# A change to a kernel

A Trainium2 kernel in raw Bass. Each change is traced through the code before it is run; then its result is given, and at the end why.

## The inputs

From the reference program:

~~~python
D_MODEL = 1024
BATCH = 1
SEQ = 256
DEPTH = 2
N_HEADS = 8
HEAD_DIM = 64
QK_WIDTH = 2 * N_HEADS * HEAD_DIM
V_WIDTH = N_HEADS * 2 * HEAD_DIM
Q_BLOCK = 128
ATTN_SCALE = HEAD_DIM ** -0.5
CONV_WIDTH = 31
D_FF = 3584
N_EXPERTS = 8
TOP_K = 2
PLE_DIM = 256
N_EVEN = (DEPTH + 1) // 2
N_ODD = DEPTH // 2
NORM_EPS = 1e-6
LN_EPS = 1e-5
kernel_name = 'hybrid_diffattn_conformer_moe_ple'
~~~

The reference program's inputs, by name, type and shape:

~~~text
x: float32 [1, 256, 1024]
p: float32 [2, 1, 256, 256]
mix_norm_g: float32 [2, 1024]
ffn_norm_g: float32 [2, 1024]
attn_w_qkv: float32 [1, 1024, 3072]
attn_w_o: float32 [1, 1024, 1024]
attn_g_q: float32 [1, 2, 64]
attn_g_k: float32 [1, 2, 64]
attn_lam_q1: float32 [1, 64]
attn_lam_k1: float32 [1, 64]
attn_lam_q2: float32 [1, 64]
attn_lam_k2: float32 [1, 64]
attn_g_sub: float32 [1, 128]
conv_w_pw1: float32 [1, 1024, 2048]
conv_b_pw1: float32 [1, 2048]
conv_w_dw: float32 [1, 31, 1024]
conv_b_dw: float32 [1, 1024]
conv_ln_g: float32 [1, 1024]
conv_ln_b: float32 [1, 1024]
conv_w_pw2: float32 [1, 1024, 1024]
conv_b_pw2: float32 [1, 1024]
ffn_w_gate: float32 [1, 1024, 3584]
ffn_w_up: float32 [1, 1024, 3584]
ffn_w_down: float32 [1, 3584, 1024]
moe_w_router: float32 [1, 1024, 8]
moe_b_router: float32 [1, 8]
moe_w_gate: float32 [1, 8, 1024, 3584]
moe_w_up: float32 [1, 8, 1024, 3584]
moe_w_down: float32 [1, 8, 3584, 1024]
ple_w_proj: float32 [2, 256, 1024]
ple_norm_g: float32 [2, 1024]
ple_gate_norm_g: float32 [2, 1024]
ple_w_gate: float32 [2, 1024, 1024]
~~~

## The kernel

This version passes the check below. Parts that the changes do not touch are left out, as marked.

~~~python
from contextlib import ExitStack
import concourse.bass as bass
from concourse import mybir
F32 = mybir.dt.float32
F32R = mybir.dt.float32r
I32 = mybir.dt.int32
ACT = mybir.ActivationFunctionType
ALU = mybir.AluOpType
AX = mybir.AxisListType.X
P = 128
CW = 512
UNIT = 2 * CW
# ... lines 13 to 15 left out
CG = 32
RING = 14
SPLIT = 4
def program(nc, x, p, mix_norm_g, ffn_norm_g, attn_w_qkv, attn_w_o, attn_g_q, attn_g_k,
# ... lines 20 to 24 left out
    _, S, D = x.shape
    T = S // P
    KT = D // P
    FF = ffn_w_gate.shape[2]
    STEPS = FF // CW
# ... lines 30 to 32 left out
    TAPS = conv_w_dw.shape[1]
    NQKV = attn_w_qkv.shape[2] // CW
    NO = D // CW
    LIGHT = P // 2
# ... lines 37 to 39 left out
    EXTRA = P // 4
# ... lines 41 to 52 left out
    U_FFN = U_WO + 4 * NO
    JOB = 3 * STEPS * 4
    U_PROJ0 = U_FFN + JOB - 4
# ... lines 56 to 64 stand in the diff
    wpw1, wpw2 = conv_w_pw1[0], conv_w_pw2[0]
    with ExitStack() as ctx:
        def sb(name, shape, dt=F32, to=ctx):
# ... lines 68 to 74 stand in the diff
        ident = sb("identity", [P, P])
        iota = sb("iota", [P, P])
        ones = sb("ones", [P, P])
        vecs = sb("column_vectors", [P, 96])
        small = sb("small", [P, 160])
        rbias = sb("router_bias", [P, NE])
# ... lines 81 to 89 stand in the diff
            ("lambda_vectors", [P, 4, HD], F32), ("stacked_identity", [P, CG], F32))
# ... lines 91 to 97 stand in the diff
        ahi, alo = overlay(("act_hi", [P, KT, S], F32R), ("act_lo", [P, KT, S], F32R))
        prob, amix, amixT, ident_r, mask_r = overlay(("prob", [P, 3, 2, 3 * P], F32), ("mixed_prob", [P, 2, 3 * P], F32),
# ... lines 100 to 106 left out
        sg, hid, hThi, hTlo, ysb, sel, selg, selT = overlay(
            ("silu_gate", [P, T, CW], F32), ("hidden", [P, T, CW], F32),
            ("hidden_T_hi", [P, T, CW], F32R), ("hidden_T_lo", [P, T, CW], F32R),
            ("expert_out", [P, D], F32), ("one_hot", [P, T, P], F32),
            ("one_hot_gated", [P, T, P], F32), ("one_hot_gated_T", [P, S], F32))
        _, hTf, _, selgl, _, hidl, sell = overlay(
            ("before_hidden_T", [P, 2 * T * CW], F32), ("hidden_T", [P, 4, P], F32),
# ... lines 114 to 120 stand in the diff
        sg_row, hid_row, hThi_row, hTlo_row = row_of(sg), row_of(hid), row_of(hThi), row_of(hTlo)
        cT, cy, csq = overlay(("conv_in_T", [P, KT, TAPS + S], F32), ("conv_out_T", [P, KT, S], F32),
                              ("conv_square", [P, KT, S], F32))
        emb, _, sgm, gbc, pThi, pTlo = overlay(
            ("embedding", [P, T, D], F32), ("beside_hidden_T", [P, D], F32), ("gate_sigmoid", [P, T, CW], F32),
# ... lines 126 to 135 stand in the diff
        def w4(b):
            at = W4_AT + b % 4 * TAPG * P
            return shared[:, at:at + TAPG * P].rearrange("p (k n) -> p k n", k=TAPG)
        ps = ctx.enter_context(nc.psum_tensor("psum", [P, 8, CW], F32))
# ... lines 140 to 154 left out
        piece_in = [sem(f"piece_in{i}") for i in range(RING)]
        hi_done = sem("hi_done")
        lo_done = sem("lo_done")
        unit_used = sem("unit_used")
# ... lines 159 to 164 left out
        g_in = sem("g_in")
# ... lines 166 to 176 left out
        x_half = sem("x_half")
# ... lines 178 to 184 left out
        alo_done = sem("alo_done")
# ... lines 186 to 208 left out
        pT_ready = sem("pT_ready")
        pThi_done = sem("pThi_done")
        pTlo_done = sem("pTlo_done")
        e_sq = sem("e_sq")
        e_std = sem("e_std")
        e_done = sem("e_done")
# ... lines 215 to 238 left out
        hf_done = sem("h_rows_done")
        sel_done = sem("one_hot_done")
        rows_ready = sem("gathered_rows_ready")
# ... lines 242 to 267 left out
        y_done = sem("y_done")
        sc_ready = sem("scatter_ready")
        sc_done = sem("scatter_added")
        scl_ready = sem("extra_scatter_ready")
        scl_done = sem("extra_scatter_added")
# ... lines 273 to 278 stand in the diff
            if s == 3:
                return slice(f * P, (f + 1) * P)
            at = f // 2 * 2 * P
            return slice(at + f % 2, at + 2 * P, 2)
        def after(n, per, j):
            return n if j is None else j * per + n
# ... lines 285 to 292 left out
        BGATE = [0, 16, 48, 64]
        BUP = [8, 24, 56, 68]
        BDOWN = [32, 40, 72, 80]
        HALF = BGATE[2]
# ... lines 297 to 300 left out
            def to(self, n):
                while self.next < n:
                    self.one(self.next, self.j)
                    self.next += 1
# ... lines 305 to 315 left out
        def raw(u):
            return ring[:, (u // 2) % RING, (u % 2) * UNIT:(u % 2 + 1) * UNIT]
# ... lines 318 to 325 left out
        def _(sp):
            def load(piece, src, j, kt=4):
                slot = piece % RING
                if piece >= RING:
                    sp.wait_ge(lo_done, after(2 * (piece - RING) + 2, JOB, j))
                dst = ring[:, slot, :].rearrange("p (t n) -> p t n", t=kt)
                sp.dma_start(dst, src).then_inc(piece_in[slot], 16)
# ... lines 333 to 336 left out
            def feed_forward(first, wg, wu, wd, j=None, proj=None):
                def rows(at, s):
# ... lines 339 to 369 left out
            def rows(at, wd, s, j):
# ... lines 371 to 374 left out
            def expert(first, wg, wu, wd, j=None):
                for s in range(3):
                    wide(first + GATE[s] // 2, wg, s, j)
                    if s:
                        rows(first + DOWN[s - 1] // 2, wd, s - 1, j)
                    wide(first + UP[s] // 2, wu, s, j)
                columns(first + GATE[3] // 2, wg, STEPS - 1, j)
                columns(first + UP[3] // 2, wu, STEPS - 1, j)
                rows(first + DOWN[2] // 2, wd, 2, j)
                rows(first + DOWN[3] // 2, wd, 3, j)
            def big_half(h, wg, wu, wd):
                first, j = U_MOE // 2, 1 + h
# ... lines 387 to 403 left out
            sp.wait_ge(consts_in, 16 * N_CONSTS)
# ... lines 405 to 408 left out
            feed_forward(U_FFN // 2, ffn_w_gate[0], ffn_w_up[0], ffn_w_down[0],
                         proj=ple_w_proj[0])
            for c in range(NO):
                columns((U_GATE0 + 4 * c) // 2, ple_w_gate[0], c)
            for i, c in enumerate((0, 2, 1, 3)):
# ... lines 414 to 419 stand in the diff
            def weights_of(column):
                e = sp.snap(sp.value_load(jtab[0:1, column], min_val=0, max_val=NE - 1))
                return [w[0, bass.ds(e, 1), :, :].rearrange("a k n -> (a k) n")
                        for w in (moe_w_gate, moe_w_up, moe_w_down)]
            big = weights_of(slice(1, 2))
            big_half(0, *big)
            expert((U_MOE + HALF) // 2, *weights_of(slice(2, 3)), 1)
# ... lines 427 to 434 stand in the diff
                for t in range(T):
                    sp.wait_ge(out_ready, T * c + t + 1)
                    sp.dma_start(out[0, t * P:(t + 1) * P, c * CW:(c + 1) * CW],
                                 xres[:, t, c * CW:(c + 1) * CW]).then_inc(stored, 16)
            sp.wait_ge(stored, 16 * NO * T)
        @block.gpsimd
        def _(pool):
# ... lines 442 to 453 left out
            for i, src in enumerate((attn_lam_q1, attn_lam_k1, attn_lam_q2, attn_lam_k2)):
                pool.dma_start(lamv[:, i, :], src.broadcast_to([P, HD])).then_inc(late_in, 16)
            pool.dma_start(wr[:, :, :], moe_w_router[0].rearrange("(t p) e -> p t e", p=P)).then_inc(late_in, 16)
            pool.dma_start(rbias[:, :], moe_b_router.broadcast_to([P, NE])).then_inc(late_in, 16)
# ... lines 458 to 474 stand in the diff
                pe.wait_ge(lo_done, after(u + 1, JOB, j))
            def three(dst, ahi_, alo_, bhi_, blo_, first, last, **kw):
                pe.matmul(dst, ahi_, bhi_, start=first, stop=False, **kw)
                pe.matmul(dst, ahi_, blo_, start=False, stop=False, **kw)
                return pe.matmul(dst, alo_, bhi_, start=False, stop=last, **kw)
            def linear_unit(u, i, banks, tiles, j=None, ah=ahi, al=alo):
                wait_unit(u, j)
                s = u % SPLIT
                for k in range(2):
                    kt = 2 * i + k
                    cols = slice(k * CW, (k + 1) * CW)
                    for t in range(tiles):
                        rows = slice(t * P, (t + 1) * P)
# ... lines 488 to 490 left out
            def linear_tiles(first, banks, j):
                for t in range(T):
                    rows = slice(t * P, (t + 1) * P)
# ... lines 494 to 515 left out
            def x_transpose(update, half, banks=4):
                pe.wait_ge(x_half, 2 * (update - 1) + half + 1)
                transpose_half(xres, half, banks)
            def linear(u0, c0, chunks, stage, update=None):
                for c in range(chunks):
                    if c0 + c >= 2:
                        pe.wait_ge(chunk_free, c0 + c - 1)
                    for i in range(4):
# ... lines 524 to 529 stand in the diff
                pe.wait_ge(h_done, after(n, STEPS, i))
# ... lines 531 to 535 left out
            def down(u, n, s, tiles, j, i, side=lambda place: None):
                pe.wait_ge(hTlo_done, after(n, STEPS, i))
# ... lines 538 to 655 left out
            def p_transpose(i, bank):
                pe.wait_ge(p_in, 32 + 16 * i)
                for k in range(2):
                    for t in range(T):
# ... lines 660 to 680 stand in the diff
                    pe.wait_ge(alo_done, 8 + 2)
                    p_transpose(0, 4)
# ... lines 683 to 694 stand in the diff
            def gate(u_gate, stage, j, late, banks=4, last=False):
                for c in range(NO):
                    if last and c == NO - 1:
                        linear_tiles(u_gate + 4 * c, banks + 2 * c, j)
                        break
                    for n in range(4):
                        if c == 0:
                            pe.wait_ge(alo_done, 4 * stage + max(n, 1) + 1)
# ... lines 703 to 736 left out
            for ch in range(KT):
# ... lines 738 to 741 left out
                for k in range(TAPG):
                    for g in range(4):
                        rows = slice(g * CG, (g + 1) * CG)
# ... lines 745 to 750 left out
            for b in range(KT):
                pe.wait_ge(csq_done, b // 2 + 1)
# ... lines 753 to 761 stand in the diff
                        last = pe.matmul(ps[:, 0, 2 * t * NE:2 * (t + 1) * NE], a[:, kt, rows], wr2[:, kt, :],
# ... lines 763 to 768 stand in the diff
            pe.matmul(ps[:, 1, NE:2 * NE], ones[:, :], m[:, 0, :], start=False, stop=True,
# ... lines 770 to 773 left out
            def gather_rows(slots, bank):
                if slots == LIGHT:
                    for t in range(T):
                        for half in range(2):
                            last = pe.matmul(ps[half * LIGHT:(half + 1) * LIGHT, bank, :], sel[:, t, 0:LIGHT],
                                             hrow[:, t, half * CW:(half + 1) * CW], start=t == 0, stop=t == T - 1)
                    last.then_inc(rows_ready, 2)
                else:
                    for half in range(2):
                        for t in range(T):
                            last = pe.matmul(ps[:, bank + half, :], sel[:, t, :], hrow[:, t, half * CW:(half + 1) * CW],
                                             start=t == 0, stop=t == T - 1)
                        last.then_inc(rows_ready, 1)
            def gather_transpose(slots, bank, n, j):
                for half in range(1 if slots == LIGHT else 2):
                    pe.wait_ge(rows_done, after(n + (2 if slots == LIGHT else half + 1), 2, j))
                    for k in range(4):
# ... lines 791 to 800 stand in the diff
                for t in range(T):
                    last = pe.transpose(ps[:, bank, t * P:(t + 1) * P], selg[:, t, :], ident[:, :])
                last.then_inc(selT_ready, 1)
            def next_rows(j, slots, bank=6):
                pe.wait_ge(selT_done, j + 1)
                pe.wait_ge(sel_done, j + 2)
                gather_rows(slots, bank)
# ... lines 808 to 815 stand in the diff
                    return GROUPS + BETWEEN + n if between else after(GROUPS + n, GROUPS, j)
                def wait_raw(u):
                    slot = (u // 2) % RING
                    pe.wait_ge(piece_in[slot],
# ... lines 820 to 834 left out
                def light_linear(unit, s, bank, middle=None):
                    for i in range(UNITS[s]):
# ... lines 837 to 842 left out
                        if s == 0 and unit == GATE[0] and i == 3 and pair is not None:
# ... lines 844 to 848 left out
                            pe.sem_inc(unit_used, JOB)
# ... lines 850 to 854 left out
                def light_down(s):
                    pe.wait_ge(ghThi_done, step(s + 1))
                    per = UNITS[s] // 2
# ... lines 858 to 868 stand in the diff
                    pe.wait_ge(gsilu_done, step(s))
                    if s == 2 and (last_job or between):
                        pe.wait_ge(selT_done, done + 1)
                    light_linear(GATE[s], s, 0, s - 1 if s else None)
                    if s == 0:
                        pe.wait_ge(sc_done, 4 * done + 4)
# ... lines 875 to 880 stand in the diff
                    next_rows(j, P)
                light_down(2)
                light_transpose(3)
                if not (last_job or between):
                    gather_transpose(P, 6, 2, j)
                light_down(3)
                pe.wait_ge(y_done, 2 * done + 2)
# ... lines 888 to 892 left out
            def small_job(j):
# ... lines 894 to 916 left out
                def small_down(s):
                    pe.wait_ge(ghTlo_done, step(s + 1))
                    for kt in range(UNITS[s]):
# ... lines 920 to 922 left out
                        rows = slice(kt * P, (kt + 1) * P)
# ... lines 924 to 941 left out
            def big_half(h):
# ... lines 943 to 1012 left out
                def down_section(s):
                    pe.wait_ge(ghTlo_done, GROUPS + seen + s + 1)
                    def main(kt):
                        rows = slice(kt * P, (kt + 1) * P)
# ... lines 1017 to 1082 left out
            def big_extra_scatter():
                pe.wait_ge(yl_done, 1)
                pe.wait_ge(y_done, 6)
                for half in range(2):
# ... lines 1087 to 1093 stand in the diff
            big_extra_scatter()
            pe.wait_ge(tab_done, 1)
            pairs, last = job_counts(pe)
# ... lines 1097 to 1107 stand in the diff
        @block.scalar
        def _(act):
            def split_hi(u, j):
                act.wait_ge(piece_in[(u // 2) % RING],
                            after(16 * (u // 2 // RING + 1), 16 * (JOB // 2 // RING), j))
                if u >= SPLIT:
                    act.wait_ge(unit_used, after(u - SPLIT + 1, JOB, j))
                act.activation(whi[:, u % SPLIT, :], raw(u), ACT.Copy).then_inc(hi_done, 1)
            split = Splitter(split_hi)
            own = Order(act, act_seq)
            rows = [(V_MIX, mix_norm_g, 16), (V_FFN, ffn_norm_g, 16), (V_PLEG, ple_gate_norm_g, 16),
                    (V_BPW1, conv_b_pw1, 16), (V_BDW, conv_b_dw, 8), (V_LNG, conv_ln_g, 8),
                    (V_LNB, conv_ln_b, 8)]
            for at, src, n in rows:
                act.dma_start(kT[at:at + n, 0, 0:P], src.rearrange("l (c n) -> (l c) n", n=P)
                              ).then_inc(consts_in, 16)
# ... lines 1124 to 1133 stand in the diff
                act.activation(std, ssum, ACT.Sqrt, bias=eps, scale=1.0 / D).then_inc(std_done, 1)
            def hi_half(tp, half, gain, banks=4):
# ... lines 1136 to 1161 left out
            for c in range(NQKV):
                q = U_QKV + 4 * c + 3
                pair = ps[:, 2 * (c % 2):2 * (c % 2) + 2, :]
# ... lines 1165 to 1251 left out
            act.wait_ge(pT_ready, 1)
            act.activation(pThi[:, :, :], ps[:, 4, :].rearrange("p (k n) -> p k n", k=2),
                           ACT.Copy).then_inc(pThi_done, 1)
# ... lines 1255 to 1262 stand in the diff
                                         ACT.Square, accum_out=hsq[:, t:t + 1])
                own.step(ins)
                act.activation(hstd[:, 0:2], hsq[:, 0:2], ACT.Sqrt, bias=eps, scale=1.0 / D).then_inc(e_std, 1)
            def gate_sigmoid(i, c, q, j, banks=4):
# ... lines 1267 to 1269 left out
                for t in range(T):
                    if by_tile and t == 0:
                        act.wait_ge(tile_done, 1)
                    elif by_tile or t == 0:
                        act.wait_ge(unit_used, after(q + 1, JOB, j))
# ... lines 1275 to 1278 left out
            square_half(2, 0)
            hi_half(12, 0, vec(V_PLEG))
            split.to(q + 4)
            square_half(2, 1)
# ... lines 1283 to 1289 stand in the diff
            split.to(q + 4)
            gate_sigmoid(0, 0, q, None)
            split.to(q + 6)
            square_half(3, 0)
# ... lines 1294 to 1329 left out
            for b in range(4):
                act.wait_ge(cent_done, b + 1)
                act.activation(csq[:, 2 * b:2 * b + 2, :], cy[:, 2 * b:2 * b + 2, :],
                               ACT.Square).then_inc(csq_done, 1)
            act.wait_ge(var_ready, 1)
            act.activation(xn[:, 0, CW:CW + S], ps[:, 3, 0:S], ACT.Sqrt, bias=lneps,
                           scale=1.0 / D).then_inc(cstd_done, 1)
            for b in range(KT):
                act.wait_ge(cn_done, b // 2 + 1)
                act.activation(csq[:, b, :], cy[:, b, :], ACT.Silu, bias=vecs[:, V_LNB + b:V_LNB + b + 1],
                               scale=vecs[:, V_LNG + b:V_LNG + b + 1]).then_inc(cs_done, 1)
# ... lines 1341 to 1350 stand in the diff
            act.activation(small[:, 140:142], small[:, 138:140], ACT.Exp).then_inc(r_step, 1)
            def gather_hi(n, j):
                for b in range(2):
                    act.wait_ge(xe_ready, after(n + b + 1, 2, j))
                    act.activation(xehi[:, 4 * b:4 * b + 4, :],
                                   ps[:, 6 + b, :].rearrange("p (k n) -> p k n", k=4),
                                   ACT.Copy).then_inc(xehi_done, 1)
            def rows_copy(slots, bank, n, j):
                if slots == LIGHT:
                    act.wait_ge(rows_ready, after(n + 2, 2, j))
                    act.activation(rows_g[:, 0, :], ps[:, bank, :], ACT.Copy).then_inc(rows_done, 2)
                else:
                    for half in range(2):
                        act.wait_ge(rows_ready, after(n + half + 1, 2, j))
                        act.activation(rows_g[:, half, :], ps[:, bank + half, :], ACT.Copy).then_inc(rows_done, 1)
            def gather_light(n, j, bank=7, last_alone=False):
                act.wait_ge(xe_ready, after(n + 2, 2, j))
# ... lines 1368 to 1379 stand in the diff
                def hidden_T(s):
                    act.wait_ge(ghT_ready, step(s + 1))
                    n = UNITS[s] // 2
                    act.activation(hTf[:, 0:n, :], ps[:, 2, 0:n * P].rearrange("p (f n) -> p f n", f=n),
                                   ACT.Copy).then_inc(ghThi_done, 1)
                act.sem_inc(hi_done, JOB)
                for s in range(GROUPS):
                    if s:
                        hidden_T(s - 1)
                    cols = UNITS[s] * HW // 4
                    act.wait_ge(lo_done, after(first + GATE[s] + UNITS[s], JOB, unit_job))
                    act.wait_ge(gh_done, step(s))
                    act.activation(sg_row[:, 0:cols], ps[:, 0, 0:cols], ACT.Silu).then_inc(gsilu_done, 1)
                    if s == 1:
                        act.wait_ge(selT_ready, done + 1)
                        act.activation(selT[:, :], ps[:, 2 if last_job else 6, 0:S], ACT.Copy).then_inc(selT_done, 1)
                if not (last_job or between):
                    rows_copy(P, 6, 2, j)
# ... lines 1398 to 1403 stand in the diff
                act.wait_ge(lo_done, after(first + JOB, JOB, unit_job))
                act.activation(ysb[:, 0:CW], ps[:, 3, :], ACT.Copy).then_inc(y_done, 2)
                if not last_job:
                    split.to(split.next + 2)
# ... lines 1408 to 1438 left out
            def big_half(h):
# ... lines 1440 to 1483 left out
                rows_copy(LIGHT, 1, 2, 1 + h)
                split.to(U_MOE + BDOWN[two] + 4)
                small_hi(two)
                extra_T(two)
# ... lines 1488 to 1494 stand in the diff
            act.wait_ge(unit_used, U_MOE + 3 * JOB)
            for half in range(2):
                act.activation(ysb[:, half * CW:(half + 1) * CW], ps[:, 4 + half, :],
                               ACT.Copy).then_inc(y_done, 1)
            act.wait_ge(tab_done, 1)
            pairs, last = job_counts(act)
# ... lines 1501 to 1519 stand in the diff
            for c in range(NO):
                split.to(U_END)
                gate_sigmoid(1, c, U_GATE1 + 4 * c + 3, last, 0)
        @block.vector
        def _(dve):
            def split_lo(u, j):
                dve.wait_ge(hi_done, after(u + 1, JOB, j))
                dve.tensor_tensor(wlo[:, u % SPLIT, :], raw(u), whi[:, u % SPLIT, :].bitcast(F32),
# ... lines 1528 to 1536 stand in the diff
                dve.wait_ge(ssq_a, 2 * r)
# ... lines 1538 to 1580 left out
            for c in range(NQKV):
                q = U_QKV + 4 * c + 3
                pair = ps[:, 2 * (c % 2):2 * (c % 2) + 2, :]
# ... lines 1584 to 1676 left out
            def feed_forward(u0, n0, j, job):
# ... lines 1678 to 1703 left out
                dve.wait_ge(unit_used, after(u, JOB, j))
# ... lines 1705 to 1708 left out
            dve.wait_ge(pThi_done, 1)
            dve.tensor_tensor(pTlo[:, :, :], ps[:, 4, :].rearrange("p (k n) -> p k n", k=2),
# ... lines 1711 to 1717 stand in the diff
                    dve.wait_ge(g_in, 32)
                for t in range(T):
                    n = own.add(dve.scalar_tensor_tensor(
                        emb[:, t, :], ps[:, banks + 2 * t:banks + 2 * t + 2, :].rearrange("p b n -> p (b n)"),
# ... lines 1722 to 1728 stand in the diff
                    own.step(dve.tensor_tensor(emb[:, t, cols], emb[:, t, cols], sgm[:, t, :], ALU.mult))
                    if t == T - 1:
                        dve.sem_inc(chunk_free, 1)
                    ins = dve.tensor_tensor(xres[:, t, cols], xres[:, t, cols], emb[:, t, cols], ALU.add)
                    if i:
                        ins.then_inc(out_ready, 1)
                    else:
                        n = own.add(ins)
                if not i:
                    own.wait(n)
                    dve.sem_inc(x_half, 1)
                    dve.wait_ge(x_half, 2 * (r - 1) + c + 1)
# ... lines 1741 to 1813 left out
            for b in range(4):
                pair = cy[:, 2 * b:2 * b + 2, :]
# ... lines 1816 to 1822 left out
            for b in range(4):
                dve.wait_ge(ahi_done, 20 + b + 1)
                dve.tensor_tensor(alo[:, 2 * b:2 * b + 2, :], csq[:, 2 * b:2 * b + 2, :],
                                  ahi[:, 2 * b:2 * b + 2, :].bitcast(F32), ALU.subtract).then_inc(alo_done, 1)
# ... lines 1827 to 1831 left out
            q = U_PW2 + 3
            split.to(q + 4)
            add_half(0, q, 0, 4)
# ... lines 1835 to 1841 stand in the diff
            square_half(4, 1)
            lo_half(6, 1, vec(V_FFN + KT))
            root(4)
            dve.wait_ge(g_in, 16)
            for t in range(T):
                dve.scalar_tensor_tensor(hrow[:, t, :], xres[:, t, :], rstd[:, t:t + 1], ysb[:, :],
                                         ALU.mult, ALU.mult).then_inc(hf_done, 1)
# ... lines 1849 to 1909 left out
            keymax, entries, over, pairs, need = (few[:, i:i + 1] for i in range(5))
# ... lines 1911 to 1974 left out
            for i, (_, dst) in enumerate(rows_of):
                n = own.add(dve.reduce_sum(dst, grid(1 + i), AX))
            own.wait(n)
            n = own.add(dve.tensor_scalar(jpos[:, :, 1:NCOL], jpos[:, :, 1:NCOL], -FAR, None, ALU.add))
# ... lines 1979 to 1984 stand in the diff
                    dve.tensor_tensor(xelo[:, 4 * b:4 * b + 4, :],
                                      ps[:, 6 + b, :].rearrange("p (k n) -> p k n", k=4),
                                      xehi[:, 4 * b:4 * b + 4, :].bitcast(F32),
                                      ALU.subtract).then_inc(xelo_done, 1)
            dve.sem_inc(sc_done, 4)
            dve.sem_inc(gh_done, GROUPS)
            dve.sem_inc(ghTlo_done, GROUPS)
# ... lines 1992 to 1994 left out
            def scatter_add(j, banks):
                for k in range(4):
                    half, t = (k % 2, k // 2) if banks[0] in (1, 4) else (k // 2, k % 2)
                    dve.wait_ge(sc_ready, 4 * j + k + 1)
# ... lines 1999 to 2005 stand in the diff
                dve.sem_inc(ghTlo_done, GROUPS)
                for s in range(GROUPS):
                    cols = UNITS[s] * HW // 4
                    dve.wait_ge(gsilu_done, step(s + 1))
                    dve.wait_ge(lo_done, after(first + UP[s] + UNITS[s], JOB, unit_job))
                    dve.wait_ge(ghT_ready, step(s))
                    dve.tensor_tensor(hid_row[:, 0:cols], sg_row[:, 0:cols], ps[:, 1, 0:cols],
                                      ALU.mult).then_inc(gh_done, 1)
                    if s == 2:
                        following()
                if gathered is not None:
                    gather_lo(gathered)
                if not between:
                    dve.wait_ge(lo_done, after(first + JOB, JOB, unit_job))
# ... lines 2020 to 2092 left out
            def big_extra_scatter():
# ... lines 2094 to 2096 left out
                for q in range(NQ):
                    rows = slice(q * EXTRA, (q + 1) * EXTRA)
# ... lines 2099 to 2126 left out
            pairs, last = job_counts(dve)
            with dve.Fori(0, pairs) as i:
# ... lines 2129 to 2132 left out
                split.j, split.next = 2 * i + 4, U_MOE
                split.to(U_MOE + 2)
                scatter_add(j, (4, 5, 3, 2))
# ... lines 2136 to 2146 stand in the diff
                dve.wait_ge(sc_ready, 4 * last + (2 * half + 2))
                cols = xres[:, :, half * CW:(half + 1) * CW]
                dve.tensor_tensor(cols, cols, ps[:, 2 * half:2 * half + 2, :], ALU.add).then_inc(x_half, 1)
            split.next = U_GATE1
            for half in range(2):
                split.to(U_GATE1 + half + 1)
                lo_half(7, half, vec(V_PLEG + KT), 0)
# ... lines 2154 to 2165 stand in the diff
          "conv_w_pw2", "conv_b_pw2", "ffn_w_gate", "ffn_w_up", "ffn_w_down",
          "moe_w_router", "moe_b_router", "moe_w_gate", "moe_w_up", "moe_w_down",
          "ple_w_proj", "ple_norm_g", "ple_gate_norm_g", "ple_w_gate"]
# ... lines 2169 to 2182 left out
~~~

## The check

Each version is built for the chip and then run in the instruction-level simulator with its race detector on. The run must end, and the outputs must be finite and agree with the reference within bounds. A version can fail by a data race, a semaphore race, a deadlock, NaN or inf, wrong values, a read of memory that it has not written, or a refusal by the build. The simulator fills memory that was never written with NaN and refuses most reads of bytes that still belong to an earlier tile.

## Change 1, to the kernel above

~~~diff
--- before.py
+++ after.py
@@ -56,9 +56,9 @@
     U_GATE0 = U_FFN + JOB + 2
     U_PW1 = U_GATE0 + 4 * NO
     U_PW2 = U_PW1 + 16
-    U_MOE = U_PW2 + 4 * NO
-    U_PROJ1 = U_MOE
-    U_GATE1 = U_PROJ1 + 2 + JOB
+    U_PROJ1 = U_PW2 + 4 * NO
+    U_MOE = U_PROJ1 + 2
+    U_GATE1 = U_MOE + JOB
     U_END = U_GATE1 + 4 * NO
     C_QKV, C_WO, C_GATE0, C_PW1, C_PW2, C_GATE1 = 0, 6, 8, 10, 14, 16
     wqkv, wo = attn_w_qkv[0], attn_w_o[0]
@@ -68,7 +68,11 @@
             return to.enter_context(nc.sbuf_tensor(name, shape, dt))
         def sem(name):
             return ctx.enter_context(nc.semaphore(name))
+        def overlay(*specs):
+            with ExitStack() as phase:
+                return [sb(name, shape, dt, phase) for name, shape, dt in specs]
         ring = sb("weight_ring", [P, RING, 2 * UNIT])
+        emb1, = overlay(("embedding_1", [P, T, D], F32))
         whi = sb("weight_hi", [P, SPLIT, UNIT], F32R)
         wlo = sb("weight_lo", [P, SPLIT, UNIT], F32R)
         xres = sb("residual", [P, T, D])
@@ -81,9 +85,6 @@
         jpos = sb("job_positions", [P, T, NCOL])
         jgate = sb("job_gates", [P, T, NCOL])
         jtab = sb("job_table", [1, NCOL + 2], I32)
-        def overlay(*specs):
-            with ExitStack() as phase:
-                return [sb(name, shape, dt, phase) for name, shape, dt in specs]
         taps, mask, upper, wr, wr2, lamv, ident4 = overlay(
             ("conv_taps", [P, KT * TAPG * 4], F32), ("causal_mask", [P, P], F32), ("strict_upper", [P, P], F32),
             ("router_raw", [P, KT, NE], F32), ("router_hi_lo", [P, KT, 2 * NE], F32R),
@@ -91,7 +92,6 @@
         xel, sgl, hTl, selTl = overlay(
             ("extra_act", [P, KT, EXTRA], F32), ("extra_silu", [P, HW], F32), ("extra_hidden_T", [P, 2, P], F32),
             ("extra_one_hot_T", [P, S], F32))
-        pnat1, pTlo1 = overlay(("p_rows_1", [P, T, 2 * P], F32), ("p_T_lo_1", [P, 2, S], F32R))
         sb("late_region", [P, 2 * HW + KT * EXTRA + S])
         hrow, = overlay(("h_rows", [P, T, D], F32))
         xn = sb("normed", [P, T, D])
@@ -114,7 +114,8 @@
             ("between", [P, 2 * T * CW - 4 * P + CW], F32), ("extra_one_hot_gated", [P, T, P], F32),
             ("behind", [P, CW - T * P + 2 * T * P + S], F32),
             ("extra_hidden", [P, HW], F32), ("extra_one_hot", [P, T, EXTRA], F32))
-        _, pThi1 = overlay(("before_p_T_hi_1", [P, 2 * T * CW + 4 * P], F32), ("p_T_hi_1", [P, 2, S], F32R))
+        _, pT1, pnat1 = overlay(("before_p_T_1", [P, KT // 2 * (TAPS + S) + 4], F32), ("p_T_1", [P, 2, S], F32),
+                                ("p_rows_1", [P, T, 2 * P], F32))
         _, scratch = overlay(("before_scratch", [P, 2 * T * CW], F32), ("table_scratch", [P, 2 * T * CW], F32))
         xe = sg[:, 1, :].rearrange("p (k n) -> p k n", k=KT)
         row_of = lambda v: v[:, :, :].rearrange("p t n -> p (t n)")
@@ -126,10 +127,11 @@
             ("norm_row", [P, D], F32), ("p_T_hi", [P, 2, S], F32R), ("p_T_lo", [P, 2, S], F32R))
         _, pnat = overlay(("before_p_rows", [P, 5 * D], F32), ("p_rows", [P, T, 2 * P], F32))
         sb("stage_region", [P, KT * (TAPS + S) + 2 * KT * S])
-        X4_PIECE = U_MOE // 2 + 2
+        X4_PIECE = U_MOE // 2 + 1
         X4W = 4 * (TAPG - 1) + S
         X4_SLOT = X4_PIECE % RING
         assert X4_SLOT + 7 <= RING
+        kept = nc.dram_tensor("kept_embedding_1", [P, T * D], F32).ap()
         shared = ring[:, X4_SLOT:X4_SLOT + 7, :].rearrange("p s n -> p (s n)")
         x4 = shared[:, 0:KT * 4 * X4W].rearrange("p (b g n) -> p b g n", b=KT, g=4)
         W4_AT = KT * 4 * X4W
@@ -273,6 +275,9 @@
         dve_seq = sem("dve_seq")
         act_seq = sem("act_seq")
         tile_done = sem("gate_tile_done")
+        emb1_ready = sem("embedding_1_ready")
+        emb1_saved = sem("embedding_1_saved")
+        emb1_in = sem("embedding_1_in")
         out_ready = sem("out_ready")
         stored = sem("stored")
         def row_tile(f, s):
@@ -414,6 +419,7 @@
                 columns((U_PW1 + 4 * i) // 2, wpw1, c)
             for c in range(NO):
                 columns((U_PW2 + 4 * c) // 2, wpw2, c)
+            load(U_PROJ1 // 2, ple_w_proj[1].rearrange("(t p) n -> p t n", p=P), None, 2)
             expert(U_MOE // 2, moe_w_gate[0, 0], moe_w_up[0, 0], moe_w_down[0, 0])
             sp.wait_ge(tab_done, 1)
             _, last = job_counts(sp)
@@ -427,8 +433,10 @@
             big_half(1, *big)
             with sp.Fori(3, last) as j:
                 expert(U_MOE // 2, *weights_of(bass.ds(j, 1)), j)
-            load(U_PROJ1 // 2, ple_w_proj[1].rearrange("(t p) n -> p t n", p=P), last, 2)
-            expert(U_PROJ1 // 2 + 1, *weights_of(bass.ds(last, 1)), last)
+            expert(U_MOE // 2, *weights_of(bass.ds(last, 1)), last)
+            sp.wait_ge(emb1_saved, 16)
+            sp.wait_ge(rows_ready, after(2, 2, last))
+            sp.dma_start(xn[:, :, :], kept.rearrange("p (t n) -> p t n", t=T)).then_inc(emb1_in, 16)
             for c in range(NO):
                 columns((U_GATE1 + 4 * c) // 2, ple_w_gate[1], c, last)
             for c in range(NO):
@@ -458,17 +466,18 @@
             def embedding_inputs(i):
                 pool.dma_start((pnat, pnat1)[i][:, :, :], p[i, 0].rearrange("(t p) d -> p t d", p=P)).then_inc(p_in, 16)
                 if i:
-                    pool.wait_ge(x_half, 10)
+                    pool.wait_ge(alo_done, 24)
+                    pool.dma_start(ysb[:, :], ffn_norm_g[1:2, :].broadcast_to([P, D])).then_inc(g_in, 16)
+                    pool.wait_ge(hf_done, T)
                 pool.dma_start(gbc[:, :], ple_norm_g[i:i + 1, :].broadcast_to([P, D])).then_inc((p_in, g_in)[i], 16)
             pool.wait_ge(x_half, 1)
             embedding_inputs(0)
             pool.wait_ge(cn_done, 1)
             pool.dma_start(cT[:, 0:4, 0:2 * P], conv_b_pw2[0:1, :].rearrange("a (c n) -> a c n", c=4)
                            .broadcast_to([P, 4, 2 * P])).then_inc(b_in, 16)
-            pool.wait_ge(alo_done, 24)
-            pool.dma_start(ysb[:, :], ffn_norm_g[1:2, :].broadcast_to([P, D])).then_inc(g_in, 16)
-            pool.wait_ge(sc_ready, 12)
             embedding_inputs(1)
+            pool.wait_ge(e_done, 2)
+            pool.dma_start(kept.rearrange("p (t n) -> p t n", t=T), emb1[:, :, :]).then_inc(emb1_saved, 16)
         @block.tensor
         def _(pe):
             def wait_unit(u, j):
@@ -524,6 +533,8 @@
                         if c == 0:
                             pe.wait_ge(alo_done, 4 * stage + i + 1)
                         linear_unit(u0 + 4 * c + i, i, 2 * ((c0 + c) % 2), T)
+                        if update == 4 and c == 0 and i == 3:
+                            p_transpose(1, 7)
                         if update is not None and c == 1 and i == 1:
                             x_transpose(update, 0)
             def hidden_transpose(n, tiles, i):
@@ -660,21 +671,21 @@
                         last = pe.transpose(ps[:, bank, k * S + t * P:k * S + (t + 1) * P],
                                             (pnat, pnat1)[i][:, t, k * P:(k + 1) * P], ident[:, :])
                 last.then_inc(pT_ready, 1)
-            def p_part(u, j, i, k, t, banks):
+            def p_part(u, j, k, t, banks):
                 wait_unit(u + k, j)
                 s = (u + k) % SPLIT
                 for half in range(2):
                     rows, cols = slice(t * P, (t + 1) * P), slice(half * CW, (half + 1) * CW)
-                    last = three(ps[:, banks + 2 * t + half, :], (pThi, pThi1)[i][:, k, rows],
-                                 (pTlo, pTlo1)[i][:, k, rows],
+                    last = three(ps[:, banks + 2 * t + half, :], pThi[:, k, rows],
+                                 pTlo[:, k, rows],
                                  whi[:, s, cols], wlo[:, s, cols], k == 0, k == 1)
                 return last
-            def p_project(u, j, i, banks):
-                pe.wait_ge(pTlo_done, i + 1)
+            def p_plain(t, half):
                 for k in range(2):
-                    for t in range(T):
-                        last = p_part(u, j, i, k, t, banks)
-                    last.then_inc(unit_used, 1 + i * k * JOB)
+                    pe.wait_ge(piece_in[U_PROJ1 // 2 % RING], 16 * (U_PROJ1 // 2 // RING + 1))
+                    last = pe.matmul(ps[:, 4 + 2 * t + half, :], pT1[:, k, t * P:(t + 1) * P],
+                                     raw(U_PROJ1 + k)[:, half * CW:(half + 1) * CW], start=k == 0, stop=k == 1)
+                return last
             def dense_side(place):
                 if place == -1:
                     x_transpose(1, 1)
@@ -683,12 +694,12 @@
                 if place == STEPS:
                     pe.wait_ge(pTlo_done, 1)
                     pe.wait_ge(silu_done, STEPS)
-                    p_part(U_PROJ0, None, 0, 0, 0, 0)
+                    p_part(U_PROJ0, None, 0, 0, 0)
                 if place == STEPS + 1:
-                    p_part(U_PROJ0, None, 0, 1, 0, 0)
+                    p_part(U_PROJ0, None, 1, 0, 0)
                     pe.wait_ge(hTlo_done, STEPS)
                     for k in range(2):
-                        p_part(U_PROJ0, None, 0, k, 1, 0).then_inc(unit_used, 1)
+                        p_part(U_PROJ0, None, k, 1, 0).then_inc(unit_used, 1)
                 if place == STEPS + 4:
                     x_transpose(2, 0)
             feed_forward(U_FFN, 0, None, None, dense_side, gap=2)
@@ -753,9 +764,12 @@
                 last = pe.matmul(ps[:, 3, 0:S], ones[:, :], csq[:, b, :], start=b == 0, stop=b == KT - 1)
             last.then_inc(var_ready, 1)
             linear(U_PW2, C_PW2, NO, 5, update=4)
+            pe.wait_ge(pThi_done, 2)
             x_transpose(4, 1)
             for kt in range(KT):
                 pe.wait_ge(alo_done, 24 + kt // 2 + 1)
+                if kt == KT // 2 - 1:
+                    p_plain(0, 0)
                 for t in range(T):
                     rows = slice(t * P, (t + 1) * P)
                     for a in (ahi, alo):
@@ -763,6 +777,8 @@
                                          start=kt == 0 and t == 0 and a is ahi, stop=kt == KT - 1 and a is alo,
                                          skip_group_check=True)
             last.then_inc(log_ready, 1)
+            p_plain(0, 1)
+            p_plain(1, 0)
             pe.wait_ge(rm_done, 1)
             m = small[:, 112:128].rearrange("p (t e) -> p t e", t=T)
             pe.matmul(ps[:, 1, 0:2 * NE], upper[:, :], m, start=True, stop=False, skip_group_check=True)
@@ -791,10 +807,13 @@
                         last = pe.transpose(ps[:, bank + half, k * P:(k + 1) * P],
                                             rows_g[:, half, k * P:(k + 1) * P], ident[:, :])
                     last.then_inc(xe_ready, 2 if slots == LIGHT else 1)
+            p_plain(1, 1).then_inc(emb1_ready, 1)
+            pe.sem_inc(lo_done, 2)
+            pe.sem_inc(unit_used, 2)
             pe.wait_ge(hf_done, T)
             pe.wait_ge(sel_done, 1)
-            gather_rows(LIGHT, 6)
-            gather_transpose(LIGHT, 7, 0, None)
+            gather_rows(LIGHT, 2)
+            gather_transpose(LIGHT, 2, 0, None)
             pe.sem_inc(ghT_ready, GROUPS)
             def select_transpose(j, bank=6):
                 pe.wait_ge(selg_done, j + 1)
@@ -808,8 +827,8 @@
             def full_scatter(half, t):
                 pe.matmul(ps[:, 2 + 2 * half + t, :], selT[:, t * P:(t + 1) * P],
                           ysb[:, half * CW:(half + 1) * CW], start=True, stop=True).then_inc(sc_ready, 1)
-            def light_job(j, last_job=False, pair=None, between=False):
-                first = U_MOE + (HALF if between else 2 if last_job else 0)
+            def light_job(j, last_job=False, pair=None, between=False, embedding=False):
+                first = U_MOE + (HALF if between else 0)
                 unit_job, done = (1, 1) if between else (j, j)
                 halves = [slice(half * LIGHT, (half + 1) * LIGHT) for half in range(2)]
                 def step(n):
@@ -858,11 +877,7 @@
                     for kt in range(UNITS[s]):
                         wide_unit(first + DOWN[s] + kt, hTf[:, kt % per, halves[kt // per]], 3,
                                   s == 0 and kt == 0, s == 3 and kt == UNITS[3] - 1)
-                if last_job:
-                    p_transpose(1, 7)
-                    pe.wait_ge(sc_done, 4 * j + 4)
-                    p_project(U_PROJ1, j, 1, 4)
-                elif pair is None:
+                if pair is None:
                     pe.sem_inc(unit_used, JOB)
                 pe.wait_ge(xe_done, j + 2)
                 for s in range(GROUPS):
@@ -875,6 +890,8 @@
                     if s in (1, 2):
                         light_down(s - 1)
                     if s == 1:
+                        if embedding:
+                            pe.wait_ge(e_done, 2)
                         select_transpose(done, 2 if last_job else 6)
                     light_linear(UP[s], s, 1)
                 if not (last_job or between):
@@ -1087,7 +1104,7 @@
                     for t in range(T):
                         pe.matmul(ps[:, 2 + 2 * half + t, :], selTl[:, t * P:(t + 1) * P],
                                   hid_row[:, half * CW:(half + 1) * CW], start=True, stop=True).then_inc(scl_ready, 1)
-            light_job(0)
+            light_job(0, embedding=True)
             big_half(0)
             light_job(2, between=True)
             big_half(1)
@@ -1097,11 +1114,7 @@
             with pe.Fori(0, pairs) as i:
                 light_job(2 * i + 3, pair=i)
                 small_job(2 * i + 4)
-            for half in range(2):
-                pe.wait_ge(y_done, 4 * pairs + (half + 5))
-                for t in range(T):
-                    full_scatter(half, t)
-            light_job(last, last_job=True)
+            light_job(last, last_job=True, pair=pairs)
             for half in range(2):
                 x_transpose(5, half, 0)
             gate(U_GATE1, 7, last, lambda c: None, 0, last=True)
@@ -1124,10 +1137,10 @@
             for at, src in ((V_GQ, attn_g_q), (V_GK, attn_g_k)):
                 act.dma_start(kT[at:at + 1, 0, 0:P], src.rearrange("l c n -> l (c n)")).then_inc(consts_in, 16)
             act.dma_start(kT[V_GSUB:V_GSUB + 1, 0, 0:P], attn_g_sub).then_inc(consts_in, 16)
-            def square_half(r, half):
+            def square_half(r, half, into=xn):
                 act.wait_ge(x_half, 2 * (r - 1) + half + 1)
                 cols = slice(half * CW, (half + 1) * CW)
-                act.activation(xn[:, 0, cols], xres[:, 0, cols], ACT.Square,
+                act.activation(into[:, 0, cols], xres[:, 0, cols], ACT.Square,
                                accum_out=ssq[:, 2 * half:2 * half + 1]).then_inc(ssq_a, 1)
             def root(r):
                 act.wait_ge(sum_done, r)
@@ -1255,8 +1268,7 @@
             root(1)
             act.wait_ge(rstd_done, 1)
             feed_forward(U_FFN, 0, None, None)
-            def embed_root(i, u_proj, j, banks=0, squares=emb):
-                act.wait_ge(unit_used, after(u_proj + 2, JOB, j))
+            def embed_root(banks=0, squares=emb):
                 for t in range(T):
                     ins = act.activation(squares[:, t, :],
                                          ps[:, banks + 2 * t:banks + 2 * t + 2, :].rearrange("p b n -> p (b n)"),
@@ -1283,7 +1295,8 @@
             split.to(q + 5)
             hi_half(12, 1, vec(V_PLEG))
             root(2)
-            embed_root(0, U_PROJ0, None)
+            act.wait_ge(unit_used, U_PROJ0 + 2)
+            embed_root()
             split.to(q + 6)
             act.wait_ge(rstd_done, 2)
             q = U_GATE0 + 3
@@ -1341,10 +1354,15 @@
                 if b % 2:
                     act.wait_ge(cs_done, b + 1)
                     act.activation(ahi[:, b - 1:b + 1, :], csq[:, b - 1:b + 1, :], ACT.Copy).then_inc(ahi_done, 1)
-            split.to(U_MOE)
+            split.to(U_PW2 + 6)
+            act.wait_ge(pT_ready, 2)
+            act.activation(pT1[:, :, :], ps[:, 7, :].rearrange("p (k n) -> p k n", k=2), ACT.Copy).then_inc(pThi_done, 1)
+            split.to(U_PROJ1)
+            split.next = U_MOE
             square_half(4, 0)
             hi_half(20, 0, vec(V_FFN + KT))
             square_half(4, 1)
+            act.sem_inc(hi_done, 2)
             hi_half(20, 1, vec(V_FFN + KT))
             root(4)
             act.wait_ge(r_step, 1)
@@ -1368,12 +1386,14 @@
                 act.activation(xe.rearrange("p (h k) n -> p k h n", h=2),
                                ps[:, bank, :].rearrange("p (k h n) -> p k h n", k=4, h=2),
                                ACT.Copy).then_inc(xe_done, 1 if last_alone else 2)
-            rows_copy(LIGHT, 6, 0, None)
-            gather_light(0, None)
+            rows_copy(LIGHT, 2, 0, None)
+            gather_light(0, None, 2)
+            act.wait_ge(emb1_ready, 1)
+            embed_root(4, emb1)
             act.sem_inc(gsilu_done, GROUPS)
             act.sem_inc(ghThi_done, GROUPS)
-            def light_job(j, last_job=False, between=False):
-                first = U_MOE + (HALF if between else 2 if last_job else 0)
+            def light_job(j, last_job=False, between=False, embedding=False):
+                first = U_MOE + (HALF if between else 0)
                 unit_job, done = (1, 1) if between else (j, j)
                 def step(n):
                     return GROUPS + BETWEEN + n if between else after(GROUPS + n, GROUPS, j)
@@ -1398,6 +1418,8 @@
                 hidden_T(3)
                 if not (last_job or between):
                     gather_hi(2, j)
+                if embedding:
+                    act.wait_ge(emb1_saved, 16)
                 if not last_job:
                     split.j, split.next = (2, U_MOE + HALF) if between else (j + 1, U_MOE)
                     split.to(split.next + 2)
@@ -1488,7 +1510,7 @@
                 gather_light(2, 1 + h, 0, last_alone=h == 1)
                 split.to(U_MOE + BDOWN[two] + UNITS[two])
                 act.wait_ge(big_lo_done, BDOWN[two] + UNITS[two])
-            light_job(0)
+            light_job(0, embedding=True)
             big_half(0)
             light_job(2, between=True)
             big_half(1)
@@ -1501,19 +1523,14 @@
             with act.Fori(0, pairs) as i:
                 light_job(2 * i + 3)
                 small_job(2 * i + 4)
-            act.wait_ge(pT_ready, 2)
-            act.activation(pThi1[:, :, :], ps[:, 7, :].rearrange("p (k n) -> p k n", k=2),
-                           ACT.Copy).then_inc(pThi_done, 1)
-            split.j, split.next = last, U_PROJ1
-            split.to(U_PROJ1 + 2)
-            embed_root(1, U_PROJ1, last, 4, xn)
+            split.j = last
             light_job(last, last_job=True)
             split.next = U_GATE1
             split.to(U_GATE1 + 3)
             for half in range(2):
                 hi_half(24, half, vec(V_PLEG + KT), 0)
             for half in range(2):
-                square_half(5, half)
+                square_half(5, half, emb)
             split.to(U_GATE1 + 4)
             root(5)
             act.wait_ge(rstd_done, 5)
@@ -1528,9 +1545,9 @@
                                   ALU.subtract).then_inc(lo_done, 1)
             split = Splitter(split_lo)
             own = Order(dve, dve_seq)
-            def square_half(r, half):
+            def square_half(r, half, into=xn):
                 cols = slice(half * CW, (half + 1) * CW)
-                dve.tensor_tensor_reduce(out=xn[:, 1, cols], in0=xres[:, 1, cols], in1=xres[:, 1, cols],
+                dve.tensor_tensor_reduce(out=into[:, 1, cols], in0=xres[:, 1, cols], in1=xres[:, 1, cols],
                                          scale=1.0, scalar=0.0, op0=ALU.mult, op1=ALU.add,
                                          accum_out=ssq[:, 2 * half + 1:2 * half + 2]).then_inc(ssq_d, 1)
             def root(r):
@@ -1711,7 +1728,7 @@
                               pThi[:, :, :].bitcast(F32), ALU.subtract).then_inc(pTlo_done, 1)
             root(1)
             feed_forward(U_FFN, 0, None, None)
-            def embed_norm(i, banks=0):
+            def embed_norm(i, banks=0, emb=emb):
                 dve.wait_ge(e_std, i + 1)
                 own.step(dve.reciprocal(hrstd[:, 0:2], hstd[:, 0:2]))
                 if i:
@@ -1722,7 +1739,7 @@
                         hrstd[:, t:t + 1], gbc[:, :], ALU.mult, ALU.mult))
                 own.wait(n)
                 dve.sem_inc(e_done, 1)
-            def gated_add(i, c, r):
+            def gated_add(i, c, r, emb=emb):
                 cols = slice(c * CW, (c + 1) * CW)
                 for t in range(T):
                     dve.wait_ge(sgm_done, 4 * i + 2 * c + t + 1)
@@ -1835,7 +1852,7 @@
             dve.sem_inc(chunk_free, 1)
             square_half(4, 0)
             q += 4
-            split.to(U_MOE)
+            split.to(U_PROJ1)
             lo_half(6, 0, vec(V_FFN + KT))
             add_half(1, q, 2, 4)
             dve.sem_inc(chunk_free, 1)
@@ -1979,6 +1996,7 @@
             own.step(dve.tensor_copy(jtab[0:1, :], trow[0:1, :]))
             dve.sem_inc(tab_done, 1)
             own.wait(n)
+            embed_norm(1, 4, emb1)
             def gather_lo(seen):
                 for b in range(2):
                     dve.wait_ge(xehi_done, seen + (b + 1))
@@ -1999,7 +2017,7 @@
                     cols = xres[:, t, half * CW:(half + 1) * CW]
                     dve.tensor_tensor(cols, cols, ps[:, banks[k], :], ALU.add).then_inc(sc_done, 1)
             def light_job(j, following, gathered=None, last_job=False, between=False):
-                first = U_MOE + (HALF if between else 2 if last_job else 0)
+                first = U_MOE + (HALF if between else 0)
                 unit_job = 1 if between else j
                 def step(n):
                     return GROUPS + BETWEEN + n if between else after(GROUPS + n, GROUPS, j)
@@ -2136,11 +2154,7 @@
                 split.to(U_MOE + 4)
                 small_job(2 * i + 4)
             scatter_add(2 * pairs + 2, (2, 3, 4, 5))
-            dve.wait_ge(pThi_done, 2)
-            dve.tensor_tensor(pTlo1[:, :, :], ps[:, 7, :].rearrange("p (k n) -> p k n", k=2),
-                              pThi1[:, :, :].bitcast(F32), ALU.subtract).then_inc(pTlo_done, 1)
-            split.j, split.next = last, U_PROJ1
-            split.to(U_PROJ1 + 2)
+            split.j = last
             one_hot_gated(bass.ds(last, 1), LIGHT)
             light_job(last, lambda: None, last_job=True)
             for half in range(2):
@@ -2154,12 +2168,12 @@
             split.to(U_GATE1 + 4)
             dve.wait_ge(x_half, 10)
             for half in range(2):
-                square_half(5, half)
+                square_half(5, half, emb)
             root(5)
-            embed_norm(1, 4)
+            dve.wait_ge(emb1_in, 16)
             for c in range(NO):
                 split.to(U_END)
-                gated_add(1, c, 6)
+                gated_add(1, c, 6, xn)
 INPUTS = ["x", "p", "mix_norm_g", "ffn_norm_g", "attn_w_qkv", "attn_w_o", "attn_g_q", "attn_g_k",
           "attn_lam_q1", "attn_lam_k1", "attn_lam_q2", "attn_lam_k2", "attn_g_sub",
           "conv_w_pw1", "conv_b_pw1", "conv_w_dw", "conv_b_dw", "conv_ln_g", "conv_ln_b",
~~~

### Trace

1. Hunks in order.
- Units: U_PROJ1 goes before U_MOE, and U_GATE1 = U_MOE + JOB.
- `emb1` is overlaid at the address of `whi`. `pT1` and `pnat1` enter the stage region.
- X4_PIECE becomes U_MOE//2+1. DRAM `kept` and three semaphores are added.
- SP: the projection piece loads once, and `kept` reloads into `xn` in the last job.
- Pool: `pnat1`, `ysb` and `gbc` loads are reordered, and `emb1` is saved.
- PE: `p_transpose(1, 7)` moves into PW2, `p_plain` fills banks 4 to 7, bookkeeping increments on lo_done and unit_used are added, and the first gather uses bank 2. `light_job` gets `embedding`, and the last job gets `pair=pairs`.
- ACT: `pT1` copy, hi_done +2, `embed_root(4, emb1)`, a wait on emb1_saved, and squares into `emb`.
- DVE: `embed_norm(1, 4, emb1)` moves early, and `gated_add` uses `xn`.

2. Numbers. C_WO = 6 gives NQKV = 6, and NO = 2. With U_QKV at 0, U_WO = 24 and U_FFN = 32. JOB = 3\*7\*4 = 84, so U_GATE0 = 118, U_PW1 = 126, U_PW2 = 142, U_PROJ1 = 150, U_MOE = 152, U_GATE1 = 236. X4_PIECE was 75+2 = 77 and is now 76+1 = 77, so the conv slots 7 to 13 stay put. JOB//2 = 42 is three turns of the ring.

3. Does `emb1` damage live weights? It has 2048 floats, which are `whi` slots 0 and 1. Units 148 and 149 sit there. ACT writes `emb1` after `act.wait_ge(emb1_ready, 1)`, which comes from a PE matmul behind all of PW2. The next split, unit 152 in slot 0, follows `act.wait_ge(emb1_saved, 16)`. Pool saves after e_done 2. Closed.

4. Stage region. `pT1` is floats 1152 to 1664 and `pnat1` 1664 to 2176. The bias rows of `cT` end below 4\*287 = 1148. `hid` (1024 to 2048) is next written by DVE in `light_job(0)`, behind `embed_norm`, which waits for e_std 2, itself behind emb1_ready. `table_scratch` starts at 2048 and meets `pnat1`'s tail, but PE's read of that precedes log_ready. `gbc` and `ysb` both occupy 4096 to 5120; Pool places `pool.wait_ge(hf_done, T)` between their loads. ACT's later `ysb` write needs lo_done from PE past its e_done 2 wait. All are ordered on the lines shown.

5. Counts. p_in reaches 48 and `p_transpose(1)` waits for 32+16 = 48. Slot 75 % 14 = 5 receives its sixth piece, so `16 * (75 // 14 + 1)` = 96 is right. g_in stands at 16 for `ysb` and 32 for `gbc`. hi_done, lo_done and unit_used each get 2 for the unsplit units 150 and 151.

6. PSUM. `p_transpose(1, 7)` uses bank 7; `pe.wait_ge(pThi_done, 2)` stands before `x_transpose(4, 1)`. `p_plain(0, 0)` writes bank 4 after alo_done 26, the first half's subtraction, and the other three calls follow the kt = 7 wait for alo_done 28. The first gather reuses bank 2 for its transpose only after rows_done. `select_transpose` to bank 6 waits for e_done 2, so the norm has finished with banks 4 to 7. No conflict appears.

7. The last job. `pair=pairs` takes the branch at i == 3; its body is only partly printed, but it holds `pe.sem_inc(unit_used, JOB)`, and `if pair is None` avoids a second one. The scatter banks 2 to 5 match `scatter_add(..., (2, 3, 4, 5))`. The users of `xn` around `rows_ready, after(2, 2, last)` are left out, as are the lines that raise sel_done for job 0. Neither can be decided here.

8. Who frees projection piece 75? `load` waits `lo_done >= 2 * (piece - RING) + 2`. Piece 89 goes to slot 89 % 14 = 5 and needs 2\*75+2 = 152. DVE stops at 150. The missing 2 come from `p_plain(1, 1).then_inc(emb1_ready, 1)` followed at once by `pe.sem_inc(lo_done, 2)`. The matmul carries emb1_ready; lo_done is raised by a separate instruction with no wait before it.

9. Is that increment behind the matmuls' reads? `p_plain(1, 1)` reads `raw(U_PROJ1 + k)`, both halves of slot 5, as its moving operand. The Trainium skill's PSUM page states that a semaphore increment on a separate sequencer instruction waits only for earlier ones to be dispatched, so it is no completion signal, and that the increment belongs on the producing engine instruction. So lo_done can reach 152 while the four last calls' matmuls still stream slot 5.

10. Does another edge order them? SP's printed `load` has only the lo_done wait; emb1_ready is awaited by ACT alone. Expert 0 loads pieces 76 to 117, and 76 to 88 need at most 2\*74+2 = 150, so piece 89 is held by exactly this increment. The wait inside the left-out `wide` is not visible, but the printed gate is the one for slot reuse. Other printed increments that publish data stand behind a wait: `own.wait(n)` before `dve.sem_inc(e_done, 1)` and `dve.sem_inc(x_half, 1)`. `act.sem_inc(hi_done, 2)` and the unit_used increment free nothing in `ring`. This one frees a buffer with nothing between.

11. Weighing. Apart from what step 7 leaves open, aliases, counts and banks close on printed lines. The weak access is SP's DMA of piece 89 into ring slot 5 against the `p_plain` matmul reads of it, joined only through an increment that does not wait for them. The forecast is a data race on that slot, with doubt over whether the simulator treats the PE increment as ordered after its matmuls.

Verdict before the run: it fails with a data race (chance of passing: 50 in 100).

### Result

The version failed with a data race.

~~~text
RaceCondition: Single-core race (core 0)
WRITE(weight_ring) without proper synchronization with prior op READ(weight_ring) which is PE instruction #2594, but this WRITE is only synchronized with PE instructions through #2591. The current op is SDMA packets on HWDGE queue of SP (qSPDynamicHW) engines 0,1,2,3,4,5,6,7,8,9,10,11,12,13,14,15 (#131 on engine 0).
Prior Instruction I-4301 :  PE Matmult wait:S[piece_in5]>=96 out=[dt.float32@psum_set+3072:[[4096, 128], [1, 512]]] in=[dt.float32@weight_ring_set+10240:[[28672, 128], [1, 512]], dt.float32@p_T_1_set+128:[[512, 128], [1, 128]]] start_tensor_calc=True stop_tensor_calc=False tile_size=(128, 128) tile_position=(0, 0) 
Current Instruction I-265 :  SP DMACopy wait:S[lo_done]>=152 out=[dt.float32@weight_ring_set+10240:[[28672, 128], [1, 2048]]] in=[dt.float32@in_moe_w_down_set+262144:[[2048, 128], [1, 2048]]] queue=qSPDynamicHW mode=Copy oob_is_err=True cce_op=AluOpType.bypass single_packet=False ant_dge_precooked=True  update:S[piece_in5]+=16
~~~

## Trying a fix

Step 9 found it: the late write is SP's slot 5 load behind `lo_done>=152`, and PE #2594 is a `p_plain(1, 0)` matmul; ordering stops at #2591. The increment needs PE to wait for `emb1_ready` first, which also covers `unit_used`.

~~~diff
--- before.py
+++ after.py
@@ -809,4 +809,5 @@
                     last.then_inc(xe_ready, 2 if slots == LIGHT else 1)
             p_plain(1, 1).then_inc(emb1_ready, 1)
+            pe.wait_ge(emb1_ready, 1)
             pe.sem_inc(lo_done, 2)
             pe.sem_inc(unit_used, 2)
~~~

The last plain matmul raises `emb1_ready` on completion, and matmuls complete in order, so `lo_done` reaches 152 only after all reads of slot 5. The count of 1 comes from work already issued, so the wait cannot deadlock, and no total changes. The risk is a fault the race hid: the embedding save, the last job's banks, or the `xn` reload, whose neighbouring lines are partly left out. A pass is somewhat likelier than not. Chance of passing: 70 in 100.

The patched version passed the check.

The pass, not run on a chip, confirms that nothing the race hid fails this check. The patch cures the fault: `pe.wait_ge(emb1_ready, 1)` puts the `lo_done` increment behind the completed reads. That the wait also covers `unit_used` is true by order, but no run tested it alone.

## Why change 1 failed

The Trainium skill's PSUM page gives the rule: an increment on a separate sequencer instruction follows dispatch, not completion. In the kernel before the change, `split_lo` protected the projection units: its subtraction itself carried `lo_done`, and PE read `whi` and `wlo`, not the ring. By that rule a chip is exposed to overwritten weights too; how often is not run.

The trace in hindsight. The forecast of a data race was right. Steps 8 and 9 decided it: the threshold, DVE's 150 and the bare increment.

Step 9 is false in "the four last calls' matmuls": there are four calls in all, and `p_plain(0, 0)` stands before the `log_ready` matmul, which PE's `rm_done` wait likely covers. Three remain: (0, 1), (1, 0) and (1, 1).

Step 7 and the remark in step 10 on `wide` rested on left-out lines. The message names `in_moe_w_down`, so piece 89 is loaded through `rows`, and `wide` was the wrong function to ask about. The first result settles the doubt of step 11: the simulator does not order the bare PE increment after its matmuls. The pass of the patched version shows that a PE wait on their completion supplies the missing order.

To carry over. When a change lets an engine read a buffer directly and frees it by hand, check that the freeing increment sits on the last reading instruction or one that completes after it, on a drain, or behind a wait for that completion; a following `sem_inc` alone does not show that the read has finished.
